# A change to a kernel

A Trainium2 kernel in Tile. Each change is traced through the code before it is run; then its result is given, and at the end why.

## The inputs

From the reference program:

~~~python
D_MODEL = 1024
BATCH = 1
SEQ = 512
DEPTH = 2
DEC_BATCH = 8
DEC_SEQ = 16
PAST_LEN = 256
CHUNK = 64
N_PREV_CHUNKS = 8
WINDOW = N_PREV_CHUNKS * CHUNK
BAND = (N_PREV_CHUNKS + 1) * CHUNK
N_HEADS = 8
HEAD_DIM = 64
ATTN_W = N_HEADS * HEAD_DIM
CONV_W = 512
CONV_K = 3
REL_CLIP = 128
N_REL = 2 * REL_CLIP + 1
D_FF = 2816
EPS = 1e-6
NEG_INF = -1e30
IN_COLS = 3 * CONV_W + 3 * ATTN_W + 2 * D_MODEL
kernel_name = "hybrid_shortconv_chunkband_macaron_step"
_drawn_inputs = setup_inputs
def setup_inputs(seed: int = 0) -> dict:
    key = jax.random.key(seed)
    ks = jax.random.split(key, 24)
    f32 = jnp.float32
    kv_rows = min(WINDOW, PAST_LEN)
    def nrm(k, shape, scale):
        return jax.random.normal(k, shape, f32) * scale
    def gain(k, shape):
        return 1.0 + 0.02 * jax.random.normal(k, shape, f32)
    return {
        "x_prompt": nrm(ks[0], (BATCH, SEQ, D_MODEL), 1.0),
        "x_sample": nrm(ks[1], (DEC_BATCH, DEC_SEQ, D_MODEL), 1.0),
        "cache_k": nrm(ks[2], (DEPTH, DEC_BATCH, kv_rows, N_HEADS, HEAD_DIM), 1.0),
        "cache_v": nrm(ks[3], (DEPTH, DEC_BATCH, kv_rows, N_HEADS, HEAD_DIM), 1.0),
        "state_conv": nrm(ks[4], (DEPTH, DEC_BATCH, CONV_K - 1, CONV_W), 1.0),
        "norm_ffn1": gain(ks[5], (DEPTH, D_MODEL)),
        "w_ffn1_gu": nrm(ks[6], (DEPTH, D_MODEL, 2 * D_FF), D_MODEL ** -0.5),
        "w_ffn1_down": nrm(ks[7], (DEPTH, D_FF, D_MODEL), D_FF ** -0.5),
        "norm_mix": gain(ks[8], (DEPTH, D_MODEL)),
        "w_in": nrm(ks[9], (DEPTH, D_MODEL, IN_COLS), D_MODEL ** -0.5),
        "b_gate": nrm(ks[10], (DEPTH, 2 * D_MODEL), 0.02),
        "w_conv": nrm(ks[11], (DEPTH, CONV_K, CONV_W), CONV_K ** -0.5),
        "rel_bias": nrm(ks[12], (DEPTH, N_HEADS, N_REL), 0.1),
        "w_conv_out": nrm(ks[13], (DEPTH, CONV_W, D_MODEL), CONV_W ** -0.5),
        "w_attn_out": nrm(ks[14], (DEPTH, ATTN_W, D_MODEL), ATTN_W ** -0.5),
        "w_o": nrm(ks[15], (DEPTH, D_MODEL, D_MODEL), D_MODEL ** -0.5),
        "norm_ffn2": gain(ks[16], (DEPTH, D_MODEL)),
        "w_ffn2_gu": nrm(ks[17], (DEPTH, D_MODEL, 2 * D_FF), D_MODEL ** -0.5),
        "w_ffn2_down": nrm(ks[18], (DEPTH, D_FF, D_MODEL), D_FF ** -0.5),
        "norm_final": gain(ks[19], (D_MODEL,)),
    }
def setup_inputs(seed=0):
    import zlib
    import numpy as np
    out = dict(_drawn_inputs(seed))
    spreads = {}
    factors = {'norm_ffn1': 3.304,
     'b_gate': 29.241,
     'rel_bias': 20.466,
     'norm_ffn2': 5.412,
     'norm_final': 8.049}
    for name, (base, spread) in spreads.items():
        noise = np.random.default_rng([zlib.crc32(name.encode()), seed]).standard_normal(out[name].shape)
        drawn = base * np.exp(spread * noise) if base else spread * noise
        out[name] = __import__('jax').numpy.asarray(drawn.astype(out[name].dtype))
    for name, factor in factors.items():
        out[name] = (out[name] * factor).astype(out[name].dtype)
    return out
~~~

## The kernel

This version passes the check below. Parts that the changes do not touch are left out, as marked.

~~~python
from contextlib import ExitStack
import numpy as np
import concourse.bass as bass
import concourse.tile as tile
from concourse import mybir
from concourse._compat import with_exitstack
from concourse.masks import make_identity
F32 = mybir.dt.float32
F32R = mybir.dt.float32r
AF = mybir.ActivationFunctionType
ALU = mybir.AluOpType
PSUM = bass.MemoryType.PSUM
P = 128
D = 1024
L = 2
SEQ = 512
NB = 8
TS = 16
T = SEQ + NB * TS
HT = T // 2
PAST = 256
H = 8
HD = 64
AW = H * HD
CW = 512
FF = 2816
KT = D // P
FT = FF // P
FH = FT // 2
CT = CW // P
CHUNK = 64
CLIP = 128
CH = 1024
EPS = 1e-6
NEG = -1e30
USEG = 2 + TS
NP = KT // 2
NT = T // P
# ... lines 39 to 44 stand in the diff
O_BG = O_GF + KT
# ... lines 46 to 51 stand in the diff
    for n in chunks:
        ms = list(range(KT)) if held else []
# ... lines 54 to 60 stand in the diff
        j0 += n
    return out + [("cut", None)] + [("down", [(m, held)]) for m in range(KT)]
def mixer_order():
    mix = lambda *rows: ("mix", rows)
    out = [("v", None)] + [mix(("q", p), ("k", p)) for p in range(AW // P)]
    for c in range(0, CT, 2):
        out += [mix(("C", c + i), ("V", c + i)) for i in range(2)] + [mix(("B", c), ("B", c + 1))]
    gates = [mix(("g", m), ("g", m + 1)) for m in range(0, 2 * KT, 2)]
    out += gates[:2] + [("co", m) for m in range(4)]
    for i, g in enumerate(gates[2:]):
        name, m = ("co", 4 + 2 * i) if i < 2 else ("ao", 2 * i - 4)
        out += [g, (name, m), (name, m + 1)]
    return out + [("o", m) for m in range(KT)]
def kinds():
    out = []
    def plain(n):
        out.extend([8] * (n // 8) + [n % 8] * (n % 8 > 0))
    def ffn(name):
        held = 0
        for what, a in ffn_order(name):
            if what == "gu":
                plain(held)
                held = 0
                out.append("gu")
            elif what == "std":
                held += 2 * KT
# ... lines 87 to 92 stand in the diff
    for l in range(L):
        ffn(f"a{l}")
        held = 0
        for what, _ in mixer_order():
            if what == "mix":
                plain(held)
                held = 0
                out.append("mix")
            else:
                held += {"v": KT * AW // P, "o": KT}.get(what, CT)
        plain(held)
        ffn(f"b{l}")
    return out
def two(ps):
    return ps[:, :, :HT]
def halves(t):
    return t.rearrange("p (a b) -> p a b", a=2)
@with_exitstack
def trunk(ctx: ExitStack, tc: tile.TileContext, xin, wst, small, pbias, samplebias, kcache, vcache,
          yout, ko, vo, co):
    nc = tc.nc
    PE, DVE, ACT, POOL, SP = nc.tensor, nc.vector, nc.scalar, nc.gpsimd, nc.sync
    cp = ctx.enter_context(tc.tile_pool(name="cp", bufs=1))
    xp = ctx.enter_context(tc.tile_pool(name="xp", bufs=1))
    hp = ctx.enter_context(tc.tile_pool(name="hp", bufs=KT))
    wp = ctx.enter_context(tc.tile_pool(name="wp", bufs=3))
    tp = ctx.enter_context(tc.tile_pool(name="tp", bufs=4))
    sp = ctx.enter_context(tc.tile_pool(name="sp", bufs=2))
    ps = ExitStack()
    banks = {}
    def layout(name, pairs):
        ps.close()
        banks.clear()
        for tag, n in (("acc", 2 * pairs), ("pr", 4 - 4 * pairs), ("att", 4)):
            if n:
                banks[tag] = ps.enter_context(
                    tc.tile_pool(name=f"{tag}{name}", bufs=n, space=PSUM, reuse_waits="tile"))
    ORDERED = {mybir.EngineType.PE, mybir.EngineType.DVE, mybir.EngineType.Activation}
    def acc(name):
        return banks["acc"].tile([P, 2, 512], F32, tag="acc", name=name)
    def att(name):
        return banks["att"].tile([P, 512], F32, tag="att", name=name)
# ... lines 135 to 138 left out
    def split(hi, lo, src):
        ACT.copy(hi, src)
        DVE.tensor_tensor(out=lo, in0=src, in1=hi.bitcast(F32), op=ALU.subtract)
    slabs, n = [], 0
    for kind in kinds():
        if kind in ("gu", "mix"):
            slabs += [(kind, n, i) for i in range(4)]
            n += 2
        else:
            slabs.append(("plain", n, kind * P))
# ... lines 149 to 152 left out
    def load(i):
        while len(raws) <= i:
            n = len(raws)
            raw = wp.tile([P, CH], F32, tag="raw", name=f"raw{n}", bufs=3)
# ... lines 157 to 160 left out
        DVE.tensor_tensor(out=out, in0=a, in1=b, op=ALU.add)
    h1, h2 = slice(0, CH // 2), slice(CH // 2, CH)
    whole = slice(0, CH)
    sources = {}
    def source(i):
        if i >= len(slabs):
            return None
        if i not in sources:
            kind, n, arg = slabs[i]
            ra = load(n)
            if kind == "plain":
                sources[i] = [(ra, slice(0, arg))]
            elif arg == 0:
                sources[i] = [(ra, whole)]
            else:
                rb = load(n + 1)
                if arg == 1 and kind == "gu":
                    st = sums[n] = pool[0].tile([P, CH], F32, tag="s65", name=f"s65_{n}", bufs=1)
# ... lines 179 to 181 left out
                elif arg == 1:
                    flush()
                    st = sums[n] = spool[0].tile([P, CH // 2], F32, tag="s6", name=f"s6_{n}", bufs=1)
# ... lines 185 to 188 left out
                elif arg == 2:
                    if kind == "gu":
# ... lines 191 to 197 left out
    def prep(i):
        if i < len(ready) or i >= len(slabs):
            return
        assert i == len(ready)
        parts = source(i)
        hi = wp.tile([P, CH], F32R, tag="whi", name=f"whi{i}", bufs=3)
        lo = wp.tile([P, CH], F32R, tag="wlo", name=f"wlo{i}", bufs=3)
        ready.append((hi, lo))
        o = 0
        for src, c in parts:
            d = slice(o, o + c.stop - c.start)
            o = d.stop
            ACT.copy(hi[:, d], src[:, c])
            pending.append((lo[:, d], src[:, c], hi[:, d]))
    def flush():
        for lo, src, hi in pending:
            DVE.tensor_tensor(out=lo, in0=src, in1=hi.bitcast(F32), op=ALU.subtract)
        pending.clear()
    used = [0]
    def slab(hold=False):
        flush()
        i = used[0]
        used[0] += 1
        while len(ready) < min(i + 2, len(slabs)):
            prep(len(ready))
            flush()
        prep(i + 2)
        if not hold:
            flush()
        return ready[i], slabs[i]
    def ahead():
        source(len(ready))
    def begin():
        prep(used[0] + 2)
    def quiet():
        used[0] += 1
        return ready[used[0] - 1]
# ... lines 235 to 237 left out
    class Tiles:
        def __init__(self):
            self.cur = None
            self.at = self.n = 0
        def take(self):
            if self.at == self.n:
                self.cur, (kind, _, width) = slab(hold[0])
                assert kind == "plain"
                self.at, self.n = 0, width // P
            j = self.at
            self.at += 1
            return tuple(c[:, j * P : (j + 1) * P] for c in self.cur)
    tiles = Tiles()
    def soon():
        return tc.high_priority(offset=300)
    def steps(ps, ops, at=()):
        n = len(ops)
        for k, (xh, xl) in enumerate(ops):
# ... lines 256 to 263 left out
    def product(ps, ops, at=()):
        for _ in steps(ps, ops, at):
            pass
    def block(ps, s, half, ops, ks, start, stop):
        for kp in ks:
            w = [z[:, (half * NP + kp) * P : (half * NP + kp + 1) * P] for z in s]
            xh, xl = ops(kp)
# ... lines 271 to 283 left out
    POOL.tensor_scalar(out=less, in0=sm[:, O_GM : O_GM + L * KT], scalar1=-1.0, scalar2=None, op0=ALU.mult)
# ... lines 285 to 288 left out
            raws.append(wp.tile([P, CH], F32, tag="raw", name="raw0", bufs=3))
# ... lines 290 to 292 left out
    def norm(name, goff, ssum):
        out = []
        for k in range(KT):
            g = sm[:, goff + k : goff + k + 1]
            hi = hp.tile([P, T], F32R, tag="hhi", name=f"hhi{name}_{k}")
            lo = hp.tile([P, T], F32R, tag="hlo", name=f"hlo{name}_{k}")
# ... lines 299 to 323 left out
    class Stats:
        def __init__(self, name):
            self.name = name
            self.s = sp.tile([P, NT], F32, tag="nrms", name=f"nrms{name}", bufs=3)
            self.r = sp.tile([P, NT], F32, tag="ninv", name=f"ninv{name}", bufs=2)
# ... lines 329 to 343 left out
        DVE.tensor_tensor(out=halves(out), in0=two(ps), in1=halves(rr), op=ALU.mult)
    class Expand(Stats):
        def __init__(self, fp, name, goff, prev):
            super().__init__(name)
            self.fp, self.goff, self.prev = fp, goff, prev
            self.ssum = fp.tile([P, T], F32, tag="ssum", name=f"ssum{name}", bufs=1)
            self.rho = fp.tile([P, T], F32, tag="rho", name=f"rho{name}", bufs=1)
            self.ops, self.late = [], []
            self.sq = self.rest = self.rr = None
            self.known = False
        def final(self, m, square=True):
            kp, odd = divmod(m, 2)
            n = f"{self.name}_{kp}"
            if not odd:
                self.E = self.fp.tile([P, 3, HT], F32, name=f"xe{n}", tag="even", bufs=1)
                hi = self.fp.tile([P, 7, HT], F32R, name=f"xhi{n}", tag=f"xhi{kp}")
                lo = self.fp.tile([P, 7, HT], F32R, name=f"xlo{n}", tag=f"xlo{kp}")
                self.ops.append((hi, lo))
            else:
                O = self.fp.tile([P, 5, HT], F32, name=f"xo{n}", tag="odd", bufs=1)
            E = self.E
            hi, lo = self.ops[kp]
# ... lines 366 to 369 left out
            B = O[:, 3:5] if odd else E[:, 0:3:2]
# ... lines 371 to 380 left out
            else:
# ... lines 382 to 389 left out
                def rest():
                    ACT.copy(hi[:, 0:3], O[:, 0:3])
                    self.late.append((lo[:, 0:3], O[:, 0:3], hi[:, 0:3]))
                    if end:
                        self.flush()
# ... lines 395 to 401 left out
        def flush(self):
            for lo, src, hi in self.late:
                DVE.tensor_tensor(out=lo, in0=src, in1=hi.bitcast(F32), op=ALU.subtract)
            self.late.clear()
# ... lines 406 to 443 left out
    def opening(fp, name, goff, n, put, tails):
        ACT.copy(early, epst)
        ex = Expand(fp, name, goff, None)
        h = []
        whi, wlo = (wp.tile([P, CH], F32R, tag=f"w{t}", name=f"w{t}0", bufs=3) for t in ("hi", "lo"))
        ready.append((whi, wlo))
        for k in range(KT):
            g = sm[:, goff + k : goff + k + 1]
            hi = hp.tile([P, T], F32R, tag="hhi", name=f"hhi{name}_{k}")
            lo = hp.tile([P, T], F32R, tag="hlo", name=f"hlo{name}_{k}")
            ACT.activation(hi, x[k], AF.Copy, scale=g)
            c = slice(k * P, (k + 2) * P)
            if k % 2 == 0:
                ACT.copy(whi[:, c], raws[0][:, c])
            DVE.scalar_tensor_tensor(out=lo, in0=x[k], scalar=g, in1=hi.bitcast(F32),
                                     op0=ALU.mult, op1=ALU.subtract)
            if k % 2 == 0:
                DVE.tensor_tensor(out=wlo[:, c], in0=raws[0][:, c], in1=whi[:, c].bitcast(F32),
                                  op=ALU.subtract)
            h.append((hi, lo))
        flush()
        made = {2: (0, 1), 3: (2, 3), 4: (4,), 5: (5, 6), 6: (7,)}
        us, gs, ps = [], [], []
        def out(i):
            j, up = divmod(i, 2)
            if not up:
# ... lines 470 to 473 left out
                else:
                    ACT.copy(halves(gs[j]), two(ps[i]))
                return
            u = tmp(f"u{name}_{j}") if j > 1 else sp.tile([P, T], F32, tag="rr", name=f"u{name}_{j}", bufs=2)
            us.append(u)
            if j:
                scaled(u, ps[i], ex.rho)
                DVE.tensor_tensor(out=u, in0=u, in1=gs[j], op=ALU.mult)
            else:
                ACT.copy(halves(u), two(ps[i]))
        def begun():
            ex.total(att(f"nps{name}"))
            ex.root()
            ex.diagonal()
        at = {2: {4: begun}, 3: {1: lambda: ex.spread([att(f"nbc{name}_{a}")[:, :HT] for a in range(2)])}}
        for i in range(2 * n):
            ps.append(acc(f"po{name}_{i}"))
            product(ps[i], h, at.get(i, {}))
            if i > 1:
                out(i - 1)
            if i == 0:
                for k in range(KT):
# ... lines 496 to 499 left out
                    if k == 4:
                        flush()
            if i == 1:
                continue
            if i == 3:
                g, u = gs[0], us[0]
                DVE.tensor_tensor(out=g, in0=g, in1=ex.rho, op=ALU.mult)
                ACT.activation(g, g, AF.Silu)
                DVE.tensor_tensor(out=u, in0=u, in1=ex.rho, op=ALU.mult)
            flush()
            for m in made.get(i, ()):
                ex.final(m, False)
            if i == 3:
                DVE.tensor_tensor(out=u, in0=u, in1=g, op=ALU.mult)
            if i == max(made):
                ex.rest()
        ahead()
        begin()
        out(2 * n - 1)
        def parts(j, u):
            hi = hp.tile([P, T], F32R, tag="hhi", name=f"ahi{name}_{j}")
            lo = hp.tile([P, T], F32R, tag="hlo", name=f"alo{name}_{j}")
            split(hi, lo, u)
            put(j, (hi, lo))
        for j in sorted(range(n), key=lambda j: j < 2):
            tails.append(lambda j=j: parts(j, us[j]))
        ex.rest = None
        return ex
    def seven(n, bank, X, c1, u2, c5, first, second, third, last):
        def new(i):
            return bank(f"m{i}{n}")[:, :HT]
        def mul(ps, s, half, x, start):
            for ks in (range(NP // 2), range(NP // 2, NP)):
                block(ps, s, half, x, ks, start, True)
                yield
# ... lines 535 to 538 left out
        yield from mul(pa, s, 0, X["11"], True)
        with soon():
            ACT.copy(c1, pa)
        pb = new("b")
        yield from mul(pb, s, 1, X["21"], True)
        with soon():
            first(pb)
        s = weights()
        yield from mul(pa, s, 0, X["N6"], False)
        with soon():
            ACT.copy(u2, pa)
        pc = new("c")
        yield from mul(pc, s, 1, X["T5"], True)
        with soon():
            ACT.copy(c5, pc)
        s = weights()
        yield from mul(pa, s, 0, X["T7"], False)
        with soon():
            second(pa)
        yield from mul(pc, s, 1, X["22"], False)
        with soon():
            third(pc)
        s = weights()
# ... lines 562 to 577 stand in the diff
            s0, s1 = quiet(), quiet()
            mul(pa, s0, 0, X11, every, True, True)
            ACT.copy(c1, pa)
            if ex.rest:
                ex.rest()
            flush()
            if new:
                add(ex.ssum, ex.ssum, ex.sq6)
                ex.add()
            for t in tails[:2]:
                t()
            mul(pc, s1, 1, XT5, every, True, True)
            ACT.copy(c5, pc)
            if new:
                mul(pb, s0, 1, X21, most, True, True)
                mul(pa, s1, 0, XN6, most, False, True)
                mul(pb, s0, 1, X21, end, True, True)
                mul(pa, s1, 0, XN6, end, False, True)
            else:
                mul(pa, s1, 0, XN6, every, False, True)
                mul(pb, s0, 1, X21, every, True, True)
            ACT.copy(u2, pa)
            add(u[:, t1], pb, c1)
            for t in tails[2:]:
                t()
            tails.clear()
            s2 = quiet()
            prep(len(ready))
            flush()
            def third():
                mul(pc, s2, 1, X22, every, False, True)
                add(u[:, t2], pc, u2)
            if new:
                third()
                ex.total(acc(f"nps{n}")[:, 0])
                ex.root()
                ex.diagonal()
                prep(len(ready))
            mul(pa, s2, 0, XT7, every, False, True)
            add(g[:, t2], pa, c5)
            flush()
            if new:
                nbc = acc(f"nbc{n}")
                ex.spread([nbc[:, a, :HT] for a in range(2)])
            DVE.tensor_tensor(out=g[:, t2], in0=g[:, t2], in1=rho[:, t2], op=ALU.mult)
            if not new:
                third()
                prep(len(ready))
                flush()
            s3 = slab(True)[0]
        else:
            s0 = quiet()
# ... lines 630 to 676 stand in the diff
        hold[0] = True
        if plain:
            ex = opening(fp, name, goff, plain, act.__setitem__, tails)
        for what, a in ffn_order(name):
            if what in ("std", "cut"):
# ... lines 682 to 688 stand in the diff
                for t in tails:
                    t()
                tails.clear()
            if after is not None and js[0] == last:
                nxt = nxt or after()
            if end and js[0] == last:
                nxt.all([act[j] for j in js])
                break
            for m, js in a:
                pd = acc(f"pd{name}_{js[0]}_{m}")
                product(pd, [act[j] for j in js])
                done = nxt and m == KT - 1
                if nxt:
                    nxt.weights(m)
                DVE.scalar_tensor_tensor(out=halves(x[m]), in0=two(pd), scalar=0.5,
                                         in1=halves(x[m]), op0=ALU.mult, op1=ALU.add)
                if not done:
                    flush()
                if nxt:
                    nxt.final(m)
        hold[0] = False
        if not nxt:
            flush()
        return nxt
    def mixer(l, after):
        with tc.tile_pool(name=f"yp{l}", bufs=1, reuse_waits="tile") as yp, \
             tc.tile_pool(name=f"op{l}", bufs=1, reuse_waits="tile") as op:
# ... lines 716 to 722 left out
            t1, t2 = slice(0, HT), slice(HT, T)
            cs = st.caps[:, t1], st.caps[:, t2], op.tile([P, HT], F32, name=f"c5{l}")
            gates = {}
            def sigmoid(g, m, scale=1.0):
                bg = O_BG + l * 2 * KT + m
                ACT.activation(g, g, AF.Sigmoid, bias=sm[:, bg : bg + 1], scale=scale)
            layout(f"a{l}", 0)
            with tc.tile_pool(name=f"mp{l}", bufs=2, reuse_waits="tile") as mp:
                cn = mp.tile([P, CT, 2 * (1 + NB)], F32, name=f"cn{l}", bufs=1)
                rr2 = mp.tile([P, T], F32, name=f"rr2{l}", bufs=1)
                def pair(n, *given):
                    return seven(f"{l}_{n}", pr, ops.X, *cs, *given)
                def upper(u):
                    return lambda pb: add(u[:, t1], pb, cs[0]), lambda pc: add(u[:, t2], pc, cs[1])
                def lower(g, scale=-1.0):
                    def by(c, src):
                        DVE.scalar_tensor_tensor(out=g[:, c], in0=src, scalar=scale, in1=rr[:, c],
                                                 op0=ALU.mult, op1=ALU.mult)
                    def second(pa):
                        add(g[:, t2], pa, cs[2])
                        by(t2, g[:, t2])
                    return second, lambda pa: by(t1, pa)
                def both(n, u, g, third, last, scale=-1.0):
                    (up1, up2), (lo2, lo1) = upper(u), lower(g, scale)
# ... lines 747 to 752 left out
                    return pair(n, up1, lo2, end1, end2)
                def gate_pair(m):
                    u, g = gates[m], gates[m + 1] = tmp(f"g{l}_{m}"), tmp(f"g{l}_{m + 1}")
                    def third():
                        DVE.tensor_tensor(out=u, in0=u, in1=rr, op=ALU.mult)
                        sigmoid(u, m)
                    return both(f"g{m}", u, g, third, lambda: sigmoid(g, m + 1))
                def others():
                    DVE.tensor_tensor(out=rr2, in0=rr, in1=rr, op=ALU.mult)
                    for c in range(0, CT, 2):
                        for i in range(c, c + 2):
                            yield from conv(l, i, pair, upper, cs[2], rr2, cn, ycs[i])
                        u, g = tmp(f"b{l}_{c}"), tmp(f"b{l}_{c + 1}")
                        def third():
                            DVE.tensor_tensor(out=u, in0=u, in1=rr, op=ALU.mult)
                            DVE.tensor_tensor(out=ycs[c], in0=ycs[c], in1=u, op=ALU.mult)
                        def last():
                            DVE.tensor_tensor(out=ycs[c + 1], in0=ycs[c + 1], in1=g, op=ALU.mult)
                        yield from both(f"b{c}", u, g, third, last)
                    POOL.dma_start(co[l], cn)
                    yield from gate_pair(0)
                with tc.manual_schedule(engines={mybir.EngineType.PE}):
                    attention(l, h, st, stats, ops, mp, yas, ycp, both, others())
            layout(f"g{l}", 1)
            with tc.tile_pool(name=f"gp{l}", bufs=1, reuse_waits="tile") as gp, \
                 tc.manual_schedule(engines=ORDERED):
                hold[0] = True
                mo = outputs(l, gp, ops.X, st, cs, ycs, yas, sigmoid, gates)
        ex = after(st)
        with tc.manual_schedule(engines=ORDERED):
            hold[0] = True
            for m in range(KT):
                po = acc(f"po{l}_{m}")
                product(po, mo)
                ex.weights(m)
                DVE.tensor_tensor(out=halves(x[m]), in0=two(po), in1=halves(x[m]), op=ALU.add)
                if m < KT - 1:
                    flush()
                ex.final(m)
        return ex
    class Operands:
        def __init__(self, l, pool, h, first, second):
            self.l, self.h = l, h
            self.ts = [tuple(pool.tile([P, 3, HT], F32R, name=f"t{i}{l}_{kp}") for i in ("hi", "lo"))
                       for kp in range(NP)]
            self.a = [halves(z) for z in first]
            self.b = [halves(second[kp % len(second)]) for kp in range(NP)]
            t1, t2 = slice(0, HT), slice(HT, T)
            of_h = lambda odd, c: lambda kp: tuple(z[:, c] for z in h[2 * kp + odd])
            made = lambda i: lambda kp: tuple(z[:, i] for z in self.ts[kp])
            self.X = {"11": of_h(0, t1), "T5": of_h(0, t2), "21": of_h(1, t1), "22": of_h(1, t2),
                      "N6": made(0), "T7": made(1), "T4": made(2)}
        def gains(self, kp):
            e, o = (O_GM + self.l * KT + k for k in (2 * kp, 2 * kp + 1))
# ... lines 807 to 809 left out
        def parts(self, hi, lo, z):
            ACT.copy(hi, z)
            DVE.tensor_tensor(out=lo, in0=z, in1=hi.bitcast(F32), op=ALU.subtract)
# ... lines 813 to 819 left out
        def late(self, kp):
            a, b = self.a[kp], self.b[kp]
            _, go, no = self.gains(kp)
# ... lines 823 to 827 left out
    def outputs(l, gp, X, st, cs, ycs, yas, sigmoid, gates):
        rr, t1, t2 = st.rr, slice(0, HT), slice(HT, T)
        spare = [gp.tile([P, 2, T], F32, name=f"mm{l}_{i}") for i in range(2)]
        mm = ycs + [spare[i // 2][:, i % 2] for i in range(CT)]
        X11, X21, X22, XN6, XT5, XT7, XT4 = (X[i] for i in ("11", "21", "22", "N6", "T5", "T7", "T4"))
        c1, u2, c5 = cs
        every = range(NP)
        def gate_pair(m, then=None):
# ... lines 836 to 838 left out
            s0 = quiet()
# ... lines 840 to 847 left out
            s1 = slab(True)[0]
# ... lines 849 to 853 left out
            s2 = slab(True)[0]
# ... lines 855 to 861 left out
            s3 = slab(True)[0]
# ... lines 863 to 868 left out
        def parts(pool, tag, name, src):
            hi, lo = (pool.tile([P, T], F32R, tag=f"{tag}{i}", name=f"{name}{i}") for i in ("hi", "lo"))
            split(hi, lo, src)
            return hi, lo
# ... lines 873 to 885 left out
        def take(y, name, srcs):
            for c, src in enumerate(srcs):
                y.append(parts(gp, f"y{c}", f"{name}{l}_{c}", src))
# ... lines 889 to 902 left out
    def attention(l, h, norms, stats, ops, mp, yas, ycp, both, others):
# ... lines 904 to 906 left out
        NQ = SEQ // P
# ... lines 908 to 925 left out
        def work():
# ... lines 927 to 935 left out
        for c in range(KT // 2):
            wh, wl = chunk()
            for kk in range(2):
                if (c, kk) in ((2, 0), (3, 1)):
                    stats[c - 2]()
                xh, xl = h[2 * c + kk]
# ... lines 942 to 952 left out
        for make, kp in ((ops.early, 0), (ops.early, 1), (ops.early, 2), (ops.late, 0), (ops.early, 3),
                         (ops.late, 1), (ops.late, 2), (ops.late, 3)):
            make(kp)
        for i, _ in enumerate(qk(0)):
# ... lines 957 to 994 left out
        def weigh(hh, s, st):
            parts = [(offs[i], (i + 1) * P) for i in range(NQ)]
# ... lines 997 to 1000 left out
        def values(p):
            pt = [mp.tile([P, offs[-1] + SEQ], F32, name=f"pt{l}_{2 * p + e}", tag="pt") for e in range(2)]
            at = [sum(P * (NQ - i) for i in range(j)) for j in range(NQ)]
# ... lines 1004 to 1042 left out
        held, ptx = {}, [None]
        def sscores(b):
# ... lines 1045 to 1053 left out
            rows = slice(b * TS, (b + 1) * TS)
# ... lines 1055 to 1125 left out
    def conv(l, c, pair, upper, c5, rr2, cn, y):
        n = f"{l}_{c}"
        t1, t2 = slice(0, HT), slice(HT, T)
# ... lines 1129 to 1132 left out
        first, half = upper(ct)
# ... lines 1134 to 1155 left out
    class Final:
        def __init__(self):
            self.st = Stats("f")
            self.ssum = [pool[0].tile([P, c.stop - c.start], F32, tag=t, name=f"fsum{a}", bufs=1)
                         for a, (c, t) in enumerate(zip(PARTS, ("ssum", "rho")))]
        def all(self, ops):
            ws = [[tiles.take() for _ in ops] for m in range(KT)]
            flush()
            rr = sp.tile([P, PARTS[0].stop], F32, tag="rr", name="frr", bufs=2)
            A, B = PARTS
            for m in range(KT):
                self.product(0, m, ops, ws[m])
                self.take(0, m, m < KT - 1)
            ends = self.ssum[0], self.sq
            for m in range(KT):
                self.product(1, m, ops, ws[m])
                if m == 1:
                    self.ps = att("npsf0")[:, : A.stop // P]
                    for b in range(A.stop // P):
                        for i, z in enumerate(ends):
                            PE.matmul(self.ps[:, b : b + 1], z[:, b * P : (b + 1) * P], ones[:, 0:1],
                                      start=i == 0, stop=i == 1)
                    self.root(0)
                if m == 4:
                    ACT.copy(rr, self.spread(0))
                if m == 5:
                    self.ps = acc("npsf1")[:, :, 0]
# ... lines 1183 to 1185 left out
                self.take(1, m, m < 4)
                if m == 2:
                    self.turn(0)
                for k in {5: (0,), 6: (1, 2)}.get(m, ()):
                    self.out(k, A, rr)
            self.add(self.sq, False, True)
            self.root(1)
            for k in range(3, 6):
                self.out(k, A, rr)
            self.turn(1)
            for k in range(6, KT):
                self.out(k, A, rr)
            ps = self.spread(1)
            for k in range(KT):
                self.out(k, B, ps)
        def product(self, a, m, ops, ws):
            n = PARTS[a].stop - PARTS[a].start
            self.pd = att(f"pdf{a}_{m}")[:, :n]
            for k, ((xh, xl), (wh, wl)) in enumerate(zip(ops, ws)):
                for j, (w, z) in enumerate(((wh, xh), (wh, xl), (wl, xh))):
                    PE.matmul(self.pd, w, z[:, PARTS[a]], start=k == 0 and j == 0,
                              stop=k == len(ops) - 1 and j == 2)
        def take(self, a, m, added):
            xm = x[m][:, PARTS[a]]
            DVE.scalar_tensor_tensor(out=xm, in0=self.pd, scalar=0.5, in1=xm, op0=ALU.mult, op1=ALU.add)
            self.sq = self.ssum[a] if m == 0 else tmp(f"sqf{a}_{m}")[:, : xm.shape[1]]
            ACT.activation(self.sq, xm, AF.Square)
            if m and added:
                add(self.ssum[a], self.ssum[a], self.sq)
        def add(self, z, start=False, stop=False):
            for b in range(2):
                PE.matmul(self.ps[:, b : b + 1], z[:, b * P : (b + 1) * P], ones[:, 0:1],
                          start=start, stop=stop)
        def root(self, a):
            cs = slice(PARTS[a].start // P, PARTS[a].stop // P)
            ACT.activation(self.st.s[:, cs], self.ps, AF.Sqrt,
                           bias=epst[:, 0:1], scale=1.0 / D)
        def turn(self, a):
            cs = slice(PARTS[a].start // P, PARTS[a].stop // P)
            DVE.reciprocal(self.st.r[:, cs], self.st.s[:, cs])
            self.st.turn(self.ssum[a], self.st.r[:, cs])
        def spread(self, a):
            ps = att(f"nbcf{a}")[:, : PARTS[a].stop - PARTS[a].start]
            PE.matmul(ps, ones, self.ssum[a], start=True, stop=True)
            return ps
        def out(self, k, c, rr):
            DVE.scalar_tensor_tensor(out=x[k][:, c], in0=x[k][:, c], scalar=sm[:, O_GF + k : O_GF + k + 1],
                                     in1=rr, op0=ALU.mult, op1=ALU.mult)
            (ACT if c == PARTS[1] and k % 2 else SP).dma_start(yout[:, k, c], x[k][:, c])
    fp = ExitStack()
    def open_pool(name):
        pool[0] = fp.enter_context(tc.tile_pool(name=name, bufs=1, reuse_waits="tile"))
    layout("f", 1)
    for l in range(L):
        if l == 0:
            open_pool("fp")
# ... lines 1242 to 1244 left out
        fp.close()
        def after(st):
            open_pool(f"fp{l}")
            return Expand(pool[0], f"b{l}", O_G2 + l * KT, st)
        ex = mixer(l, after)
# ... lines 1250 to 1255 left out
    fp.close()
    ps.close()
def _cols(w):
    k, m = w.shape
    return w.reshape(k // P, P, m // P, P).transpose(2, 0, 1, 3)
def _stream(i):
    def chunks(tiles):
        if not tiles:
            return np.zeros((0, P, CH), np.float32)
        t = np.concatenate([z.reshape(-1, P, P) for z in tiles])
        t = np.concatenate([t, np.zeros((-len(t) % 8, P, P), t.dtype)])
        return t.reshape(-1, 8, P, P).transpose(0, 2, 1, 3).reshape(-1, P, CH)
    out = []
    for l in range(L):
        def ffn(name, gu, down):
            g, u = _cols(gu[:, :FF]), _cols(gu[:, FF:])
            d = _cols(down)
            parts, held = [], []
            for what, a in ffn_order(name):
                if what == "gu":
                    if held:
                        parts.append(chunks(held))
                    held = []
                    parts.append(chunks([z[a][o::2] for z in (u, g) for o in range(2)]))
                elif what == "std":
                    held += [g[a], u[a]]
# ... lines 1282 to 1287 stand in the diff
        out.append(ffn(f"a{l}", i["w_ffn1_gu"][l], i["w_ffn1_down"][l]))
        w = i["w_in"][l]
        B, C, V, q, k, v, g = np.split(w, np.cumsum([CW, CW, CW, AW, AW, AW]), axis=1)
        q, k = _cols(q), _cols(k)
        rows = {"q": q, "k": k, "B": _cols(B), "C": _cols(C), "V": _cols(V), "g": _cols(g),
                "co": _cols(i["w_conv_out"][l]), "ao": _cols(i["w_attn_out"][l]), "o": _cols(i["w_o"][l])}
        held = []
        for what, m in mixer_order():
            if what == "v":
                out.append(v.reshape(KT // 2, 2, P, AW).transpose(0, 2, 1, 3).reshape(-1, P, CH))
            elif what == "mix":
                out.append(chunks(held))
                held = []
                out.append(chunks([rows[name][a][o::2] for name, a in m for o in range(2)]))
            else:
                held.append(rows[what][m])
        out.append(chunks(held))
        out.append(ffn(f"b{l}", i["w_ffn2_gu"][l], i["w_ffn2_down"][l]))
    return np.concatenate(out)
def _layout(inputs):
    i = {n: np.asarray(a) for n, a in inputs.items()}
    tok = np.concatenate([i["x_prompt"].reshape(SEQ, D), i["x_sample"].reshape(NB * TS, D)])
    xin = tok.T.reshape(KT, P, T).transpose(1, 0, 2)
    def cols(a):
# ... lines 1312 to 1360 left out
~~~

## The check

Each version is built for the chip and then run in the instruction-level simulator with its race detector on. The run must end, and the outputs must be finite and agree with the reference within bounds. A version can fail by a data race, a semaphore race, a deadlock, NaN or inf, wrong values, a read of memory that it has not written, or a refusal by the build. The simulator fills memory that was never written with NaN and refuses most reads of bytes that still belong to an earlier tile. Tile gives a tile its slot at its first write; tiles of one tag take their slots in the order in which the code first writes them, while other ready work may be reordered; a deadlock over slots is found when the kernel is built.

## Change 1, to the kernel above

~~~diff
--- before.py
+++ after.py
@@ -39,6 +39,7 @@
 FFNS = {"a0": ((4, 2, 4, 4, 4, 4), 4), "b0": ((2, 4, 4, 4, 8), 0),
         "a1": ((2, 4, 4, 4, 4, 4), 0), "b1": ((2, 4, 4, 4, 5, 3), 0)}
 PARTS = slice(0, 3 * P), slice(3 * P, T)
+TURNS = (('d1c', 'e1a', 'e1b'), ('e3', 'e4', 'e7'))
 XT4, XN6, XT7, X21, X22, X11, XT5 = range(7)
 UW = 2 + SEQ + NB * USEG
 O_G1, O_GM, O_G2, O_GF = 0, L * KT, 2 * L * KT, 3 * L * KT
@@ -46,6 +47,15 @@
 O_WC = O_BG + L * 2 * KT
 O_ST = O_WC + L * 3 * CT
 NSM = O_ST + L * CT * NB * 2
+def chunk_at(name, j):
+    at = 0
+    for n in FFNS[name][0]:
+        if j < at + n:
+            return at, n
+        at += n
+def by_seven(name, j):
+    at, n = chunk_at(name, j)
+    return n == 4 and at >= FFNS[name][1] and at + n < FT
 def ffn_order(name):
     chunks, plain = FFNS[name]
     out, held, j0 = [], [], 0
@@ -54,7 +64,10 @@
         step = max(2, -(-KT // n))
         for j in range(j0, j0 + n):
             out.append(("std" if j < plain else "gu", j))
-            if ms:
+            if ms and by_seven(name, held[0]):
+                out.append(("rows", (ms[:4], held)))
+                ms = ms[4:]
+            elif ms:
                 out.append(("down", [(m, held) for m in ms[:step]]))
                 ms = ms[step:]
         held = list(range(j0, j0 + n))
@@ -87,6 +100,10 @@
             elif what == "cut":
                 plain(held)
                 held = 0
+            elif what == "rows":
+                plain(held)
+                held = 0
+                out.append("gu")
             else:
                 held += sum(len(js) for _, js in a)
         plain(held)
@@ -562,16 +579,20 @@
         yield from mul(pa, s, 0, X["T4"], False)
         with soon():
             last(pa)
-    def gate_up(fp, n, ex, first, turned, tails, put, j):
+    def gate_up(fp, n, ex, first, turned, tails, put, j, pair, later):
         pa, pb, pc = (att(f"p{i}{n}")[:, :HT] for i in "abc")
         def cap(name):
-            return fp.tile([P, HT], F32, tag="cap", name=f"{name}{n}", bufs=4)
+            return fp.tile([P, 2, HT], F32, tag="cap", name=f"{name}{n}", bufs=5)
         def mul(ps, s, half, x, ks, start, stop):
             block(ps, s, half, lambda kp: tuple(z[:, x] for z in ex.ops[kp]), ks, start, stop)
+        def spot(name):
+            for p in later:
+                p.go(name)
         every, most, end = range(NP), range(NP - 1), range(NP - 1, NP)
         g, u = tmp(f"g{n}"), tmp(f"u{n}")
         t1, t2 = slice(0, HT), slice(HT, T)
-        c1, u2, c5 = (cap(f"{i}_") for i in ("c1", "u2", "c5"))
+        c1, u2 = (z[:, i] for i, z in enumerate([cap("c1_")] * 2))
+        c5 = cap("c5_")[:, 0]
         rho = ex.rho
         if first:
             new = not ex.known
@@ -630,47 +651,176 @@
             mul(pa, s0, 0, X11, every, True, True)
             ACT.copy(c1, pa)
             prep(used[0] + 1)
+            spot("e1a")
             for t in tails:
                 t()
             tails.clear()
+            spot("e1b")
             flush()
+            spot("e1c")
             mul(pb, s0, 1, X21, every, True, True)
             add(u[:, t1], pb, c1)
             s1 = slab(True)[0]
+            spot("e2")
             flush()
             mul(pa, s1, 0, XN6, every, False, True)
             ACT.copy(u2, pa)
+            spot("e3")
             mul(pc, s1, 1, XT5, every, True, True)
             ACT.copy(c5, pc)
             s2 = slab(True)[0]
+            spot("e4")
             mul(pa, s2, 0, XT7, every, False, True)
             add(g[:, t2], pa, c5)
             DVE.tensor_tensor(out=g[:, t2], in0=g[:, t2], in1=rho[:, t2], op=ALU.mult)
             flush()
+            spot("e5")
             ahead()
             mul(pc, s2, 1, X22, every, False, True)
             add(u[:, t2], pc, u2)
             s3 = slab(True)[0]
             ahead()
+            spot("e6")
         mul(pa, s3, 0, XT4, every, False, True)
         DVE.tensor_tensor(out=g[:, t1], in0=pa, in1=rho[:, t1], op=ALU.mult)
         ACT.activation(g, g, AF.Silu, scale=-1.0)
+        spot("e7")
         flush()
+        spot("e8")
         def tail():
             begin()
             DVE.tensor_tensor(out=g, in0=g, in1=rho, op=ALU.mult)
-            DVE.tensor_tensor(out=u, in0=u, in1=g, op=ALU.mult)
-            flush()
             hi = hp.tile([P, T], F32R, tag="hhi", name=f"ahi{n}")
             lo = hp.tile([P, T], F32R, tag="hlo", name=f"alo{n}")
-            split(hi, lo, u)
+            if pair:
+                pair.product(n, u, g, hi, lo)
+            else:
+                DVE.tensor_tensor(out=u, in0=u, in1=g, op=ALU.mult)
+                flush()
+                split(hi, lo, u)
             put(j, (hi, lo))
             ahead()
         tails.append(tail)
         if first and turned:
             tails.append(ex.inverse)
+    class Pair:
+        def __init__(self, fp, name, i, later, spots):
+            self.fp, self.name, self.i, self.later, self.spots = fp, name, i, later, spots
+            self.E = None
+        def parts(self, hi, lo, z):
+            ACT.copy(hi, z)
+            DVE.tensor_tensor(out=lo, in0=z, in1=hi.bitcast(F32), op=ALU.subtract)
+        def product(self, n, u, g, hi, lo):
+            odd = self.E is not None
+            if not odd:
+                E = self.E = self.fp.tile([P, 3, HT], F32, name=f"de{n}", tag="even", bufs=1)
+                DVE.tensor_tensor(out=E[:, 0:3:2], in0=halves(u), in1=halves(g), op=ALU.mult)
+                DVE.tensor_tensor(out=E[:, 1], in0=E[:, 0], in1=E[:, 2], op=ALU.subtract)
+                flush()
+                self.parts(halves(hi), halves(lo), E[:, 0:2])
+            else:
+                O = self.O = self.fp.tile([P, 5, HT], F32, name=f"do{n}", tag="odd", bufs=1)
+                DVE.tensor_tensor(out=O[:, 3:5], in0=halves(u), in1=halves(g), op=ALU.mult)
+                flush()
+                self.parts(halves(hi), halves(lo), O[:, 3:5])
+                self.later.append(self)
+                self.work, self.step = self.rest(), 0
+            (self.odd if odd else self.even)(hi, lo)
+        def go(self, spot):
+            while self.step < 3 and self.spots[self.step] == spot:
+                next(self.work)
+                self.step += 1
+        def even(self, hi, lo):
+            self.X = {X11: (hi[:, :HT], lo[:, :HT]), XT5: (hi[:, HT:], lo[:, HT:])}
+        def odd(self, hi, lo):
+            self.X.update({X21: (hi[:, :HT], lo[:, :HT]), X22: (hi[:, HT:], lo[:, HT:])})
+        def rest(self):
+            E, O = self.E, self.O
+            for o, a, b in ((XN6, E[:, 1], O[:, 4]), (XT4, O[:, XN6], O[:, 3])):
+                DVE.scalar_tensor_tensor(out=O[:, o], in0=a, scalar=-1.0, in1=b,
+                                         op0=ALU.mult, op1=ALU.subtract)
+            DVE.tensor_tensor(out=O[:, XT7], in0=O[:, 4], in1=E[:, 2], op=ALU.subtract)
+            yield
+            hi, lo = (hp.tile([P, T], F32R, tag=f"h{i}", name=f"t{i}{self.name}") for i in ("hi", "lo"))
+            th, tl = (self.fp.tile([P, HT], F32R, tag=f"t4{i}{self.i}", name=f"t4{i}{self.name}", bufs=1)
+                      for i in ("hi", "lo"))
+            ACT.copy(halves(hi), O[:, 1:3])
+            ACT.copy(th, O[:, 0])
+            yield
+            for l, h, z in ((halves(lo), halves(hi), O[:, 1:3]), (tl, th, O[:, 0])):
+                DVE.tensor_tensor(out=l, in0=z, in1=h.bitcast(F32), op=ALU.subtract)
+            self.X.update({XN6: (hi[:, :HT], lo[:, :HT]), XT7: (hi[:, HT:], lo[:, HT:]), XT4: (th, tl)})
+            yield
+    def down_rows(fp, n, ms, pairs, tails, later):
+        A, B = acc(f"da{n}"), acc(f"db{n}")
+        C = [att(f"dc{n}_{u}")[:, :HT] for u in range(2)]
+        banks2 = lambda z: [z[:, u, :HT] for u in range(2)]
+        t1, t2 = slice(0, HT), slice(HT, T)
+        def mul(ps, s, half, x, start):
+            for u in range(2):
+                for i, pair in enumerate(pairs):
+                    kp = half * NP + 2 * u + i
+                    w = [z[:, kp * P : (kp + 1) * P] for z in s]
+                    xh, xl = pair.X[x]
+                    for j, (a, b) in enumerate(((w[0], xh), (w[0], xl), (w[1], xh))):
+                        PE.matmul(ps[u], a, b, start=start and i == 0 and j == 0,
+                                  stop=i == 1 and j == 2, skip_group_check=True)
+        def stage(name, src, scale=0.5):
+            z = fp.tile([P, 2, HT], F32, tag="cap", name=f"{name}{n}", bufs=5)
+            if isinstance(src, list):
+                for u in range(2):
+                    ACT.activation(z[:, u], src[u], AF.Copy, scale=scale)
+            else:
+                ACT.activation(z, two(src), AF.Copy, scale=scale)
+            return z
+        def send(z, r, c):
+            for u in range(2):
+                POOL.dma_start(x[ms[2 * u + r]][:, c], z[:, u], accum_op=ALU.add)
+        def take(src, r, c, scale=0.5):
+            for u in range(2):
+                xs = x[ms[2 * u + r]][:, c]
+                DVE.scalar_tensor_tensor(out=xs, in0=src[u], scalar=scale, in1=xs, op0=ALU.mult, op1=ALU.add)
+        def spot(name):
+            for p in later:
+                p.go(name)
+        s0 = quiet()
+        mul(banks2(A), s0, 0, X11, True)
+        spot("d1a")
+        send(stage("c1_", A), 0, t1)
+        prep(used[0] + 1)
+        spot("d1b")
+        for t in tails:
+            t()
+        tails.clear()
+        flush()
+        spot("d1c")
+        mul(banks2(B), s0, 1, X21, True)
+        send(stage("p2_", B), 0, t1)
+        s1 = slab(True)[0]
+        flush()
+        spot("d2")
+        mul(banks2(A), s1, 0, XN6, False)
+        u2 = stage("u2_", A)
+        spot("d3")
+        mul(C, s1, 1, XT5, True)
+        c5 = stage("c5_", C, -0.5)
+        s2 = slab(True)[0]
+        spot("d4")
+        mul(banks2(A), s2, 0, XT7, False)
+        take(banks2(A), 1, t2, -0.5)
+        send(c5, 1, t2)
+        flush()
+        ahead()
+        mul(C, s2, 1, X22, False)
+        take(C, 0, t2)
+        send(u2, 0, t2)
+        s3 = slab(True)[0]
+        ahead()
+        mul(banks2(A), s3, 0, XT4, False)
+        send(stage("c4_", A, -0.5), 1, t1)
+        flush()
     def ffn(name, fp, ex, goff, after, end=False):
-        act, tails = {}, []
+        act, tails, later, pairs = {}, [], [], {}
         nxt = None
         chunks, plain = FFNS[name]
         last = FT - chunks[-1]
@@ -682,7 +832,19 @@
                 continue
             if what == "gu":
                 turned = after is not None and not end
-                gate_up(fp, f"{name}_{a}", ex, a == plain, turned, tails, act.__setitem__, a)
+                pair = None
+                if by_seven(name, a):
+                    i, odd = divmod(a - chunk_at(name, a)[0], 2)
+                    if not odd:
+                        at = chunk_at(name, a)[0]
+                        rows = at and by_seven(name, at - 1)
+                        pairs[a] = Pair(fp, f"{name}_{a}", i, later, TURNS[0 if rows and not i else 1])
+                    pair = pairs[a - odd]
+                gate_up(fp, f"{name}_{a}", ex, a == plain, turned, tails, act.__setitem__, a, pair, later)
+                continue
+            if what == "rows":
+                ms, js = a
+                down_rows(fp, f"{name}_{js[0]}_{ms[0]}", ms, [pairs[j] for j in js[::2]], tails, later)
                 continue
             js = a[0][1]
             if js[0] == last or len(a) * len(js) >= KT:
@@ -1282,6 +1444,12 @@
                 elif what == "cut":
                     parts.append(chunks(held))
                     held = []
+                elif what == "rows":
+                    parts.append(chunks(held))
+                    held = []
+                    ms, js = a
+                    parts.append(chunks([d[m][js[0] + o : js[-1] + 1 : 2] for r in range(2)
+                                         for o in range(2) for m in ms[r::2]]))
                 else:
                     held += [d[m][js[0] : js[-1] + 1] for m, js in a]
             return np.concatenate(parts + [chunks(held)])
~~~

### Trace

1. Hunks in order.
- `TURNS`: two triples of spot names.
- `chunk_at`, `by_seven`: choose chunks of four, not plain and not last.
- `ffn_order`: emits `("rows", (ms[:4], held))`. `kinds`: such an entry is a `"gu"` group of four slabs over two raw chunks.
- `gate_up`: `cap` grows to `[P, 2, HT]`, bufs 5; c1 and u2 share a tile; spots call `p.go`; `tail` may call `pair.product`.
- `Pair`: tags `even`, `odd`, `hhi`, `hlo`, and new `t4hi0/1`, `t4lo0/1`.
- `down_rows`: two `acc` tiles, two `att` tiles, five `cap` tiles, accumulating POOL DMAs into `x`.
- `ffn` dispatches; `_stream` packs the weights.

2. Which chunks are taken? In a0 the starts are 0, 4, 6, 10, 14, 18; those at 6, 10 and 14 qualify (18+4 = 22 is not below FT). b0 and b1 give 2, 6, 10; a1 gives 2, 6, 10, 14. The following chunk always has at least four members, so `ms` of 8 is spent as 4 after its first j and 4 after its second. For a0 the order is gu10, rows0(6..9), gu11, rows1, gu12, gu13. No row is left over.

3. Weight packing against indexing. `chunks([d[m][js[0]+o : js[-1]+1 : 2] for r.. for o.. for m in ms[r::2]])` gives, for r=0: m0 even (2 tiles), m2 even, m0 odd, m2 odd, eight tiles making one raw chunk; r=1 makes the second with m1 and m3. The reader uses `kp = half * NP + 2 * u + i`: half 0 is even, u picks m0 or m2, i picks the pair. The target `x[ms[2 * u + r]]` agrees for u=1, r=1: ms[3]. `kinds` and `_stream` both close the held plain tiles first. Indices agree.

4. Is the algebra right? Put even halves B11, B12 and odd halves B21, B22. `E[:,1]` = B11−B12, stored as XT5. XN6 = −E1−B22 = B12−B11−B22. XT4 = −XN6−B21. XT7 = B22−B12. The printed gate code returns its second row negated (`AF.Silu, scale=-1.0`), which fits summed weights S5 = A21+A22, S6 = S5+A11, S7 = A11+A21, although those lines are left out. Then row 0, t2 = A11·B11 + S6·XN6 + S5·XT5 + third product: in rows, `u2` at +0.5 and C at +0.5. Row 1, t2 is −0.5·A and `c5` at −0.5. Row 1, t1 is `c4_` at −0.5. Row 0, t1 is `c1_` plus `p2_`. The signs match the gate's own, and 0.5 matches the old residual step.

5. Are all operands made before rows reads them? Pair (6,7): gu7's tail runs in gu8 between e1a and e1b (the two-member held chunk gives len(a)·len(js) = 4, below KT, assuming the printed condition guards the tails loop). Spots e3, e4, e7 of gu8 finish it. Pair (8,9): gu9's tail runs in gu10, whose e3, e4, e7 precede rows0. Pair (10,11) has `rows` true and takes d1c, e1a, e1b: its odd tail runs in rows1 just before d1c, then gu12 does the rest. Pair (12,13) finishes in gu14. Every X entry exists before `pair.X[x]`.

6. Can `even` and `odd`, with one buffer, be overwritten early? E of (8,9) is written in gu9; (6,7) read E at e3 of gu8 and O until e7. E of (10,11) is written in rows0, after e7 of gu10. E of (12,13) is written in gu13, after e1b of gu12. `t4hi0` is rewritten at e1a of gu12, after rows1's last matmul. No overlap.

7. Does `hhi`, with 8 slots, deadlock? Chunk 6 holds four products plus two `t` tiles, six. rows0 adds ahi10, rows1 adds ahi11: eight. The ninth, t10, is written at e1a of gu12 and waits for rows1's matmuls, already in the PE stream ahead of it. With spots e3.. the same holds at chunk 18 and at b0's eight-member chunk: the ninth comes after rows1. `hlo` follows the same order. The cycle does not form.

8. Weight slots, three each. If the last slab is i, ready reaches i+2. In rows s0 is i+1; `prep(used[0] + 1)` is i+3, and the tail's `begin()` is i+4, whose slot belongs to s0. Its ACT copy waits for `mul(banks2(B), s0, 1, X21, True)`. Does that matmul need later ACT or DVE work? It needs s0, older X21 and B's slot, whose former reader came earlier. It proceeds.

9. PSUM. Each u has its own bank (`z[:, u, :HT]` of `[P,2,512]`, or one att tile). `start` falls on the first matmul only, so the zero region the Trainium skill's PSUM page describes clears nothing else. C takes two of four att slots; gate's pa, pb, pc have their readers issued earlier. Reads in mid-accumulation are tracked by tile.

10. Accumulating DMA. POOL issue is the required engine for accumulate, both sides SBUF and F32. The skill's DMA page warns that another write landing between read and write is lost. `c1_` and `p2_` target the same `x` bytes, and `take` then `send(c5, 1, t2)` do too; Tile's RAW/WAW tracking on `x` puts a semaphore wait between. The `cap` source is also held until the DMA ends; five slots suffice for one rows block, and reuse of their slots waits on DMAs.

11. Space. Growth is 12800−5120 for `cap` plus 5120 for t4: 12800 bytes. Printed tiles: x 20480, hp 40960, wp 36864, tmp (if four of `[P,T]`) 10240, sp about 5280, fp now 109056 (xhi/xlo 71680, ssum/rho 5120, even 3840, odd 6400, cap 12800, t4 5120, s65 4096). That is about 222880, plus constants of some 2 KiB. The physical 224 KiB is 229376; the usual 16 KiB scratch would leave about 208 KiB. The scratch size of this build and the allocator's set-up are not printed. This stays open, and is the one place where a refusal could come.

12. Weighing. Algebra, packing, slot orders and waits close. The riskiest new access is the accumulating DMA into `x`, closed by Tile's tracking of `POOL.dma_start(x[ms[2 * u + r]][:, c], ...)`. SBUF space is the main doubt, as a build refusal. The forecast is a pass, with that reserve.

Verdict before the run: it passes the check (chance of passing: 66 in 100).

### Result

The version passed the check.

## Why change 1 passed

A near version deadlocked:

~~~text
DeadlockException: Deadlock detected!
Tile raw33_2171 (needed by I-2172, InstDMACopy from kernel.py::174) is waiting for a slot of tag 'raw' of pool 'wp' (bufs=3); all of that tag's slots are held by raw30_1960, raw31_2030, raw32_2104.
Tile t4hia0_8_1_1969 (needed by I-1971, InstTensorCopy from kernel.py::700) is waiting for a slot of tag 't4hi0' of pool 'fp' (bufs=1); all of that tag's slots are held by t4hia0_6_0_1625.
If the tiles on a line above must be live at the same time, raise bufs= for their tag or give some of them another tag.
  line 1478, in kernel: with tile.TileContext(nc) as tc:
~~~

From that version to this one (the hunks that bear on the fault; 7 others are left out):

~~~diff
--- before.py
+++ after.py
@@ -694,6 +705,6 @@
             tails.append(ex.inverse)
     class Pair:
-        def __init__(self, fp, name, i, later):
-            self.fp, self.name, self.i, self.later = fp, f"{name}_{i}", i % 4 // 2, later
+        def __init__(self, fp, name, i, later, spots):
+            self.fp, self.name, self.i, self.later, self.spots = fp, name, i, later, spots
             self.E = None
         def parts(self, hi, lo, z):
@@ -725,11 +741,16 @@
                                          op0=ALU.mult, op1=ALU.subtract)
             DVE.tensor_tensor(out=O[:, XT7], in0=O[:, 4], in1=E[:, 2], op=ALU.subtract)
+            yield
             hi, lo = (hp.tile([P, T], F32R, tag=f"h{i}", name=f"t{i}{self.name}") for i in ("hi", "lo"))
-            self.parts(halves(hi), halves(lo), O[:, 1:3])
             th, tl = (self.fp.tile([P, HT], F32R, tag=f"t4{i}{self.i}", name=f"t4{i}{self.name}", bufs=1)
                       for i in ("hi", "lo"))
-            self.parts(th, tl, O[:, 0])
+            ACT.copy(halves(hi), O[:, 1:3])
+            ACT.copy(th, O[:, 0])
+            yield
+            for l, h, z in ((halves(lo), halves(hi), O[:, 1:3]), (tl, th, O[:, 0])):
+                DVE.tensor_tensor(out=l, in0=z, in1=h.bitcast(F32), op=ALU.subtract)
             self.X.update({XN6: (hi[:, :HT], lo[:, :HT]), XT7: (hi[:, HT:], lo[:, HT:]), XT4: (th, tl)})
-    def down_rows(fp, n, ms, pairs, tails):
+            yield
+    def down_rows(fp, n, ms, pairs, tails, later):
         A, B = acc(f"da{n}"), acc(f"db{n}")
         C = [att(f"dc{n}_{u}")[:, :HT] for u in range(2)]
@@ -807,5 +837,7 @@
                     i, odd = divmod(a - chunk_at(name, a)[0], 2)
                     if not odd:
-                        pairs[a] = Pair(fp, f"{name}_{a}", i, later)
+                        at = chunk_at(name, a)[0]
+                        rows = at and by_seven(name, at - 1)
+                        pairs[a] = Pair(fp, f"{name}_{a}", i, later, TURNS[0 if rows and not i else 1])
                     pair = pairs[a - odd]
                 gate_up(fp, f"{name}_{a}", ex, a == plain, turned, tails, act.__setitem__, a, pair, later)
~~~

The place that could most easily break is the one-slot `t4hi0`/`t4lo0` storage. In a0, `down_rows` for chunk 6 to 9 needs the `XT4` operands of pairs (6,7) and (8,9) together, and each comes from `tag=f"t4{i}{self.i}"` with `bufs=1`. What keeps it right is that `Pair.__init__` now stores `i` itself in `self.i`: `divmod(..., 2)` has already made the index 0 or 1, so the pairs get `t4hi0` and `t4hi1`.

The near version set `i % 4 // 2`, which is 0 for both indices. The message shows it: `t4hia0_8_1_1969`, index 1, waits for tag `t4hi0`, held by `t4hia0_6_0_1625`. That holder's last readers are the `XT4` matmuls of the rows blocks. Pair (8,9) must be expanded before them, since they need its operands too. The `raw` line is likely a knock-on.

In the passing version tag `t4hi0` is next written by pair (10,11) at `e1a` of gu12, after both rows blocks of chunk 6.

The rule, slots per tag held by live tiles, comes from the message and the check. The new timing of `rest` alone, with the old index, is not run; pair (8,9) would still be expanded in gu10, before the rows blocks.

On a chip. No chip run of this version is shown, and a pass in the simulator leaves that open.

The trace in hindsight. Step 6 decided it: `t4hi0` is "rewritten at e1a of gu12, after rows1's last matmul", which holds. It never said that pair (8,9) lands in `t4hi1`, though that separation is what the near version lacked; step 1 only lists the tags. Step 7's `hhi` count of eight and step 11's 222880 bytes recount. The pass settles the space doubt of step 11 for this build and the slot questions of steps 6, 7 and 8. Step 4 leans on left-out lines for the summed weights, step 11 on guessed `tmp` tiles and constants.

To carry over. When a tag name carries an index and has one slot, compute that index for every tile that one consumer needs at once, especially where the caller has already divided it.
